# Two-layer network: RWKV, S5 and sparse-attention mixers, cross-attention and FFN

A Trainium2 kernel in Tile, and a series of changes to it. Each change is traced through the code, then its result is given.

Each layer computes its input projections, runs three mixers (`rwkv`, `s5`, `nsa`), gates and sums them through the up-projections, and then applies cross-attention and the FFN. Weights stream by `nc.sync` DMA into `raw` tiles and are split into a high and a low float32r part, so that `mm3` forms each product from three matmuls. Python generators emit the code: `drive` advances the main one and the side mixers in turn, and the dictionary `st` keeps a consumer from being written before its producer. PSUM is shared by tag `mm` with `MM` = 3 slots and tag `px` with five; SBUF working tiles come from size classes such as `b2`, `b4` and `b8` and from named tags such as `th`. The scheduler derives all semaphores from the tile accesses and lets a tile wait until a slot of its tag is released.

## The inputs

The reference program's inputs, by name, type and shape:

~~~text
x: float32 [1, 256, 1024]
mem: float32 [1, 256, 1024]
norm_gains: float32 [2, 6, 1024]
mem_norm: float32 [2, 1024]
w_in: float32 [2, 1024, 5656]
nsa_cmp_pos_k: float32 [2, 32, 64]
nsa_cmp_pos_v: float32 [2, 32, 64]
nsa_ck_w1: float32 [2, 2048, 256]
nsa_ck_w2: float32 [2, 256, 64]
nsa_cv_w1: float32 [2, 2048, 256]
nsa_cv_w2: float32 [2, 256, 64]
rwkv_mu: float32 [2, 1024]
rwkv_w0: float32 [2, 256]
rwkv_w2: float32 [2, 64, 256]
rwkv_a0: float32 [2, 256]
rwkv_a2: float32 [2, 64, 256]
rwkv_g2: float32 [2, 128, 256]
rwkv_k_k: float32 [2, 256]
rwkv_k_a: float32 [2, 256]
rwkv_r_k: float32 [2, 4, 64]
rwkv_ln_w: float32 [2, 256]
rwkv_ln_b: float32 [2, 256]
s5_lam_re: float32 [2, 16, 64]
s5_lam_im: float32 [2, 16, 64]
s5_log_dt: float32 [2, 16]
s5_b_re: float32 [2, 16, 64, 16]
s5_b_im: float32 [2, 16, 64, 16]
s5_c_re: float32 [2, 16, 16, 64]
s5_c_im: float32 [2, 16, 16, 64]
s5_d: float32 [2, 16, 16]
s5_w_glu: float32 [2, 256, 256]
w_up_nsa: float32 [2, 512, 1024]
w_up_rwkv: float32 [2, 256, 1024]
w_up_s5: float32 [2, 256, 1024]
w_out: float32 [2, 1024, 1024]
xa_w_q: float32 [2, 1024, 256]
xa_w_k: float32 [2, 1024, 256]
xa_w_v: float32 [2, 1024, 256]
xa_w_o: float32 [2, 256, 1024]
ffn_w_gate: float32 [2, 1024, 2816]
ffn_w_up: float32 [2, 1024, 2816]
ffn_w_down: float32 [2, 2816, 1024]
~~~

## The kernel

This version passes the check below. Parts that the changes do not touch are left out, as marked.

~~~python
import math
from contextlib import ExitStack
import numpy as np
import concourse.bass as bass
import concourse.tile as tile
from concourse import mybir
F = mybir.dt.float32
R = mybir.dt.float32r
I32 = mybir.dt.int32
AF = mybir.ActivationFunctionType
OP = mybir.AluOpType
AX = mybir.AxisListType
PSUM = bass.MemoryType.PSUM
RT = (1, 1, 1)
L = 2
D = 1024
S = 256
P = 128
KT = D // P
MM = 3
DFF = 2816
NF = DFF // P
CDEC = math.exp(-0.5)
SCALE = 64 ** -0.5
NEG = -1e30
EPS = 1e-6
LN_EPS = 64e-5
CONST_COLS = {}
def _consts():
    p = np.arange(P)
    parts = []
    def add(name, a):
        a = np.asarray(a, np.float32).reshape(P, -1)
        CONST_COLS[name] = (sum(x.shape[1] for x in parts), a.shape[1])
        parts.append(a)
    add("I", np.eye(P))
    add("blk", (p[:, None] // 64 == p[None, :] // 64))
    add("blk2", (p[:, None] // 64 == np.arange(2)[None, :]))
    s = p % 64
    t = np.arange(64)
    add("mlp", np.stack([s[:, None] < t[None, :], s[:, None] <= t[None, :]], 1))
    add("m0T", (s[:, None] == t[None, :] - 1) & (t[None, :] % 2 == 1))
    add("I64", s[:, None] == t[None, :])
    for i in range(1, 6):
        b = 1 << i
        add(f"mx{i}", (s[:, None] // (2 * b) == t[None, :] // (2 * b)) & (s[:, None] % (2 * b) >= b)
            & (t[None, :] % (2 * b) < b))
    add("rst", np.broadcast_to((np.arange(S) % 64 != 0)[None, :], (P, S)))
    add("cau", np.where(t[None, :] <= s[:, None], 0.0, NEG))
    tok = 64 * np.arange(4)[None, :] + s[:, None]
    ok = (16 * np.arange(16) + 31)[None, None, :] <= tok[:, :, None]
    ok[:, :, 15] = False
    add("cmpm", np.broadcast_to(np.where(ok, 0.0, NEG)[:, :, None, :], (P, 4, 2, 16)))
    add("rowm", tok >= 31)
    add("I4", p[:, None] % 32 == np.arange(32)[None, :])
    sel = np.zeros((P, 2, P))
    for h in range(4):
        sel[h, h // 2, 64 * (h % 2):64 * (h % 2) + 64] = 1
    add("sel", sel)
    inv = (np.float32(1.0) / (np.float32(10000.0) ** (np.arange(0, 64, 2, dtype=np.float32) / np.float32(64)))).astype(np.float32)
    ang = (np.arange(S, dtype=np.float32)[:, None] * inv[None, :]).astype(np.float32).astype(np.float64)
    c = np.cos(ang).reshape(2, P, 32).transpose(1, 0, 2)
    sn = np.sin(ang).reshape(2, P, 32).transpose(1, 0, 2)
    add("cc", np.concatenate([c, c], -1))
    add("ss", np.concatenate([-sn, sn], -1))
    return np.ascontiguousarray(np.concatenate(parts, 1))
CONSTS = _consts()
COLS = {}
# ... lines 69 to 72 left out
        def add(name, a):
            COLS[name] = (sum(x.shape[1] for x in parts), a.shape[1])
            parts.append(a)
# ... lines 76 to 91 left out
MATS = {}
def _mats(v):
    out = []
    for l in range(L):
        parts = []
        def add(name, a):
            a = a.reshape(P, -1)
            MATS[name] = (sum(x.shape[1] for x in parts), a.shape[1])
            parts.append(a)
# ... lines 101 to 104 left out
        for n in ("re", "im"):
            b = v["s5_b_" + n][l]
            B = np.zeros((4, 2, 16, 2, 2, 64), np.float32)
            C = np.zeros((2, 64, 8, 2, 16), np.float32)
# ... lines 109 to 118 left out
def _ctiles(w):
    l, k, n = w.shape
    return w.reshape(l, k // P, P, n // P, P).transpose(0, 3, 2, 1, 4).reshape(l, n // P, P, k)
def _rows(w):
    l, k, n = w.shape
    return w.reshape(l, k // P, P, n).transpose(0, 2, 1, 3)
U = 1024
Z_ORDER = (6, 7, 2, 3, 0, 1, 4, 5, 8, 9)
KV2 = ((0, 3), (3, 6), (6, 8))
UNITS = {}
def _weights(v):
    parts = []
    def add(name, a):
        l, n, _, k = a.shape
        UNITS[name] = (sum(x.shape[1] for x in parts), n, k)
        if k < U:
            a = np.concatenate([a, np.zeros((l, n, P, U - k), a.dtype)], -1)
        parts.append(a)
    def rows(w, per):
        r = _rows(w)
        l, _, k, n = r.shape
        return r.reshape(l, P, k // per, per * n).transpose(0, 2, 1, 3)
    w = v["w_in"]
    o_kv, o_ng, o_rw, o_s5, o_mg = 512, 1280, 1304, 2328, 2584
    add("q", rows(w[:, :, :512], 2))
    add("rs", _ctiles(w[:, :, o_rw:o_mg])[:, list(Z_ORDER)])
    add("kv1", rows(w[:, :, 512:1024], 2))
    r = _rows(w[:, :, 1024:1304])
    r = np.concatenate([r, np.zeros((L, P, 1, 280), r.dtype)], 2)
    add("kv2", r.reshape(L, P, 3, 840).transpose(0, 2, 1, 3))
    mg = _ctiles(w[:, :, o_mg:])
    add("mg", mg[:, 8:])
    un = v["w_up_nsa"].reshape(L, 2, 4, 64, D).transpose(0, 2, 1, 3, 4).reshape(L, 512, D)
    up = _ctiles(np.concatenate([un, v["w_up_rwkv"], v["w_up_s5"]], 1))
    add("up", np.stack([mg[:, :8], up], 2).reshape(L, 16, P, U))
    add("wo", np.concatenate([rows(v["w_out"][:, :, :512], 2), rows(v["w_out"][:, :, 512:], 2)], 1))
    add("xk", _ctiles(v["xa_w_k"]))
    add("xv", rows(v["xa_w_v"], 4))
    add("xq", rows(v["xa_w_q"], 4))
    add("xo", rows(v["xa_w_o"], 1))
    fg, fu = v["ffn_w_gate"], v["ffn_w_up"]
    add("guf", rows(np.concatenate([fg[:, :, :256], fu[:, :, :256]], 2), 2))
    add("gu", np.stack([_ctiles(fg[:, :, 256:]), _ctiles(fu[:, :, 256:])], 2).reshape(L, 2 * NF - 4, P, U))
    add("wd", v["ffn_w_down"].reshape(L, NF, P, D))
    a = np.concatenate(parts, 1)
    return a
def layout(v):
    a = {"consts": CONSTS, "cols": _cols(v), "mats": _mats(v), "w": _weights(v)}
    a["x"] = v["x"].reshape(S, D)
    a["mem"] = v["mem"].reshape(S, D)
    a["gains"] = v["norm_gains"]
    a["w1"] = np.stack([_rows(v["nsa_ck_w1"]), _rows(v["nsa_cv_w1"])], 1)
    return {k: np.ascontiguousarray(x) for k, x in a.items()}
def body(tc, t, dbg):
    nc = tc.nc
    V, A, G, PE = nc.vector, nc.scalar, nc.gpsimd, nc.tensor
    V, A, G, PE = (WRAP(e) if WRAP else e for e in (V, A, G, PE))
    def phz(s):
        PHASE[0] = s
    ctx = ExitStack()
    const = ctx.enter_context(tc.tile_pool(name="const", bufs=1))
    wp = ctx.enter_context(tc.tile_pool(name="wp", bufs=2))
    ap = ctx.enter_context(tc.tile_pool(name="ap", bufs=1))
    pp = ctx.enter_context(tc.tile_pool(name="pp", bufs=1, space=PSUM))
    RAWS, AHEAD = 3, 3
    uid = [0]
    BUFS = {"tiny": 20, "b1": 12, "b2": 19, "b4": 6, "b8": 4}
    def nm(s):
        uid[0] += 1
        return f"{s}_{uid[0]}"
    def sb(shape, dt=F, tag=None, bufs=None):
        n = 1
        for s_ in shape[1:]:
            n *= s_
        if tag is None:
            for k_, w_ in (("tiny", 64), ("b1", 256), ("b2", 512), ("b4", 1024), ("b8", 2048)):
                if n <= w_:
                    tag = k_
                    break
            bufs = BUFS[tag]
        return ap.tile(list(shape), dt, tag=tag, name=nm(tag), bufs=bufs or 1)
    def ps(shape=(P, 512), tag="px", bufs=8 - MM, dt=F):
        return pp.tile(list(shape), dt, tag=tag, name=nm(tag), bufs=bufs)
    def dump(name, a):
        if name in dbg:
            nc.sync.dma_start(dbg[name], a)
    ident = const.tile([P, P], F, name="ident")
# ... lines 206 to 210 left out
    cst = const.tile([P, CONSTS.shape[1] - P], F, name="cst")
    C = {k_: cst[:, o - P:o - P + n] for k_, (o, n) in CONST_COLS.items() if k_ != "I"}
    def tr(out, in_):
        k = in_.shape[0]
        n = 1
        p0 = 0
        PE.transpose(out, in_, ident[:k, :k])
    def split(dst_h, dst_l, src, eng=V):
        A.activation(dst_h, src, AF.Copy)
        eng.tensor_tensor(dst_l, src, dst_h.bitcast(F), op=OP.subtract)
    class Weights:
        def __init__(self, order):
            self.todo = order
            self.raw = []
            self.ready = []
            self.n = self.m = 0
            self.engs = [V]
        def load(self, d):
            while self.n < len(self.todo) and len(self.raw) < d:
                l, u, k = self.todo[self.n]
                raw = wp.tile([P, U], F, tag="raw", name=nm("raw"), bufs=RAWS)
                nc.sync.dma_start(raw[:, :k], t["w"][l, u, :, :k])
                self.raw.append((raw, k))
                self.n += 1
        def ahead(self, d):
            while len(self.ready) < d:
                self.load(1)
                if not self.raw:
                    return
                raw, k = self.raw.pop(0)
                h = wp.tile([P, U], R, tag="wh", name=nm("wh"), bufs=AHEAD + 1)
                lo = wp.tile([P, U], R, tag="wl", name=nm("wl"), bufs=AHEAD + 1)
                split(h[:, :k], lo[:, :k], raw[:, :k], self.engs[self.m % len(self.engs)])
                self.ready.append((h, lo))
                self.m += 1
        def get(self):
            self.ahead(1)
            w = self.ready.pop(0)
            self.ahead(AHEAD)
            self.load(RAWS)
            return w
        def cols(self):
            return tuple(a.rearrange("p (a b) -> p a b", b=P) for a in self.get())
        def rows(self, per, n):
            h, lo = self.get()
            return [(h[:, q * n:(q + 1) * n], lo[:, q * n:(q + 1) * n]) for q in range(per)]
    def mm3(out, lh, ll, rh, rl, start, stop):
        PE.matmul(out, lh, rh, start=start, stop=False)
        PE.matmul(out, lh, rl, start=False, stop=False)
        PE.matmul(out, ll, rh, start=False, stop=stop)
    def wstat(out, w, xT, nk=KT, k0=0, start=True, stop=True):
        for k in range(nk):
            mm3(out, w[0][:, k0 + k, :], w[1][:, k0 + k, :], xT[0][:, k, :], xT[1][:, k, :],
                start and k == 0, stop and k == nk - 1)
    def rsqrt(h, n):
        i = sb([P, n], I32)
        V.tensor_scalar(i, h.bitcast(I32), -0.5, -554214945.0, op0=OP.mult, op1=OP.add)
        y = i.bitcast(F)
        for it in range(3):
            q = sb([P, n])
            if n == 1:
                V.scalar_tensor_tensor(q, y, h, y, op0=OP.mult, op1=OP.mult)
            else:
                V.tensor_tensor(q, y, y, op=OP.mult)
                V.tensor_tensor(q, q, h, op=OP.mult)
            y2 = sb([P, n])
            V.scalar_tensor_tensor(y2, q, -1.5, y, op0=OP.add, op1=OP.mult)
            y = y2
        return y
    def rstd_of(sq, n=1, inv=1.0 / D, eps=EPS):
        h = sb([P, n])
        V.tensor_scalar(h, sq, 0.5 * inv, 0.5 * eps, op0=OP.mult, op1=OP.add)
        return rsqrt(h, n)
    def scaled(x):
        y = sb([P, D])
        a = sb([P, 1])
        A.activation(y, x, AF.Square, accum_out=a)
        V.tensor_scalar(y, x, rstd_of(a), None, op0=OP.mult)
        return y
    class NormT:
        def __init__(self, g):
            self.g = g
            self.h, self.l = sb([P, KT, S], R), sb([P, KT, S], R)
            self.hl = self.h, self.l
            self.r = [None, None]
        def tile(self, i, x):
            sl = slice(i * P, (i + 1) * P)
            g = self.g
            for k in range(0, KT, 4):
                pt = ps([P, 4, P])
                for kk in range(4):
                    tr(pt[:, kk], x[:, (k + kk) * P:(k + kk + 1) * P])
                for kk in range(4):
                    n = k + kk
                    A.activation(self.h[:, n, sl], pt[:, kk], AF.Copy, scale=g[:, n:n + 1])
                    V.scalar_tensor_tensor(self.l[:, n, sl], pt[:, kk], g[:, n:n + 1],
                                           self.h[:, n, sl].bitcast(F), op0=OP.mult, op1=OP.subtract)
        def stat(self, i, x):
            a = sb([P, 1])
            A.activation(sb([P, D]), x, AF.Square, accum_out=a)
            self.r[i] = sb([P, 1], F, "rstd", 6)
            V.tensor_copy(self.r[i], rstd_of(a))
        def row(self):
            pt = ps([P, S])
            for i in range(2):
                PE.matmul(pt[:, i * P:(i + 1) * P], self.r[i].to_broadcast([P, P]), ident, start=True, stop=True)
            self.R = sb([P, S], F, "row", 1)
            A.activation(self.R, pt, AF.Copy)
    class Post:
        def __init__(self, x, g):
            self.x, self.g, self.yg, self.a = x, g, sb([P, D]), sb([P, 2])
            self.junk = sb([P, 512])
        def half(self, i, y):
            sl = slice(i * 512, (i + 1) * 512)
            A.activation(self.junk, y, AF.Square, accum_out=self.a[:, i:i + 1])
            V.tensor_mul(self.yg[:, sl], y, self.g[:, sl])
        def end(self):
            s1 = sb([P, 1])
            V.tensor_add(s1, self.a[:, 0:1], self.a[:, 1:2])
            r = rstd_of(s1)
            for i in range(2):
                sl = slice(i * 512, (i + 1) * 512)
                V.scalar_tensor_tensor(self.x[:, sl], self.yg[:, sl], r, self.x[:, sl], op0=OP.mult, op1=OP.add)
    def gain_row(l, n):
        g = sb([P, D])
        src = t["gains"][l, n]
        nc.scalar.dma_start(g, bass.AP(tensor=src.tensor, offset=src.offset, ap=[[0, P], [1, D]]))
        return g
    def gstt(out, a, sc, b, op0, op1):
        u = sb([P] + list(out.shape[1:]))
        G.tensor_scalar(u, a, sc, None, op0=op0)
        G.tensor_tensor(out, u, b, op=op1)
    def exp_small(x, n):
        k = lambda: sb([P, n])
        xc, kf, r = k(), k(), k()
        G.tensor_scalar(xc, x, -104.0, 89.0, op0=OP.max, op1=OP.min)
# ... lines 347 to 370 left out
    def params(l):
        cols = sb([P, t["cols"].shape[2]], F, "cols", 2)
        nc.scalar.dma_start(cols, t["cols"][l])
        mats = sb([P, t["mats"].shape[2]], F, "mats", 1)
        c = {k_: cols[:, o:o + n] for k_, (o, n) in COLS.items()}
        m = {k_: mats[:, o:o + n] for k_, (o, n) in MATS.items()}
        m["all"] = mats
        return c, m
    def load_mats(l, m):
        nc.scalar.dma_start(m["all"], t["mats"][l])
    def rwkv(st, c, m):
# ... lines 382 to 396 left out
        for j in range(2):
            PE.matmul(pw[:, j], m["wa2"][0:64, j * P:(j + 1) * P], wa[0:64], start=True, stop=True)
        for j in range(2):
            PE.matmul(pa[:, j], m["wa2"][64:128, j * P:(j + 1) * P], wa[64:128], start=True, stop=True)
        for j in range(2):
            PE.matmul(pg[:, j], m["g2"][:, j * P:(j + 1) * P], sg, start=True, stop=True)
        sw = sb([P, 2, S])
        ta = sb([P, 2, S])
        g = sb([P, 2, S])
        for j in range(2):
            A.activation(sw[:, j], pw[:, j], AF.Tanh, scale=0.5, bias=half[:, j:j + 1])
        for j in range(2):
            A.activation(ta[:, j], pa[:, j], AF.Tanh, scale=0.5, bias=half[:, 2 + j:3 + j])
        A.activation(g, pg, AF.Copy)
        V.tensor_scalar(sw, sw, 1.0, None, op0=OP.add)
        cs = sb([P, 2, S])
        for j in range(2):
            V.tensor_tensor_scan(cs[:, j], C["rst"], sw[:, j], 0.0, op0=OP.mult, op1=OP.add)
        dt = sb([P, 2, 4, 65], F, "dt", 1)
        G.memset(dt[:, :, :, 0:1], 1.0)
        cs4 = cs.rearrange("p j (c t) -> p j c t", t=64)
        for j in range(2):
            A.activation(dt[:, j, :, 1:65], cs4[:, j], AF.Exp, scale=-0.5 * CDEC)
        di = sb([P, 2, 4, 64])
        A.activation(di, cs4, AF.Exp, scale=0.5 * CDEC)
        while st["nz"] < 4:
            yield
        sq = sb([P, 2, S])
        for j in range(2):
            A.activation(sq[:, j], k[:, j], AF.Square, scale=c["k_k"][:, j:j + 1])
        km = sb([P, 2, S])
        for j in range(2):
            V.tensor_scalar(km[:, j], ta[:, j], half[:, 4 + j:5 + j], half[:, 6 + j:7 + j], op0=OP.mult, op1=OP.add)
        V.tensor_mul(km, km, k)
        yield
# ... lines 432 to 454 left out
        AR = sb([P, 2, 4, 2, 64])
# ... lines 456 to 466 left out
        HQ = (slice(0, 64), slice(64, 128))
        LK = sb([P, 2, 8, 2, 64])
        LP, KM = LK[:, 0], LK[:, 1]
        def prods(src, dst):
            for j in range(2):
                pl = ps([P, 4, 2, 64])
                for c_ in range(4):
                    for q in HQ:
                        PE.matmul(pl[q, c_].rearrange("p a b -> p (a b)"), src[q, j, c_],
                                  AR[q, j, c_].rearrange("p a b -> p (a b)"), start=True, stop=True)
                V.tensor_mul(dst[:, 4 * j:4 * j + 4].rearrange("p u a b -> p u (a b)"),
                             pl.rearrange("p u a b -> p u (a b)"),
                             C["mlp"][:, None, :].to_broadcast([P, 4, P]))
# ... lines 480 to 486 left out
        def extra():
            prods(kt_, KM)
            yield
            while st["nz"] < 8:
                yield
            TM = []
            for src in (bt, kt_, v.rearrange("p j (c t) -> p j c t", t=64)):
                pt = ps([P, 2, 2, P])
                for j in range(2):
                    for i in range(2):
                        tr(pt[:, j, i], src[:, j, 2 * i:2 * i + 2].rearrange("p c t -> p (c t)"))
                o = sb([P, 8, 64])
                o5 = o.rearrange("p (j i c) k -> p j i c k", j=2, i=2)
                for hp in range(2):
                    for cp in range(2):
                        if hp == cp:
                            A.activation(o5[HQ[hp], :, :, cp], pt[HQ[cp], :, :, HQ[hp]], AF.Copy)
                        else:
                            V.tensor_copy(o5[HQ[hp], :, :, cp], pt[HQ[cp], :, :, HQ[hp]])
                TM.append(o)
                yield
            st["tm"] = TM
            bo = sb([P, 2, S])
            for j in range(2):
                V.scalar_tensor_tensor(bo[:, j], r[:, j], c["r_k"][:, j:j + 1], km[:, j], op0=OP.mult, op1=OP.mult)
            yield
            pbo = ps([P, 2, S])
            PE.matmul(pbo.rearrange("p j t -> p (j t)"), C["blk"], bo.rearrange("p j t -> p (j t)"),
                      start=True, stop=True)
            V.tensor_mul(bo, pbo, v)
            st["bo"] = bo
            yield
        ex = extra()
        od = lambda a, lv: a.rearrange("p u (m two b) -> p u m two b", two=2, b=1 << lv)[:, :, :, 1, :]
        for lv in range(1, 6):
            px = ps([P, 8, 64])
            for u in range(8):
                for q in HQ:
                    PE.matmul(px[q, u], LP[q, u, 0, :], Tn[q, u], start=True, stop=True)
            X = sb([P, 8, 64])
            V.tensor_mul(X, px, bc(C[f"mx{lv}"], 64))
            next(ex, None)
            yield
            pq = ps([P, 8, 32])
            for u in range(8):
                for q in HQ:
                    PE.matmul(pq[q, u], X[q, u], od(Tt, lv)[q, u], start=True, stop=True)
            V.tensor_add(od(Tt, lv), od(Tt, lv), pq.rearrange("p u (m b) -> p u m b", b=1 << lv))
            if lv < 5:
                V.transpose(Tn, Tt)
            next(ex, None)
            yield
        for _ in ex:
# ... lines 540 to 543 left out
        JQ = [(j, q) for j in range(2) for q in HQ]
# ... lines 545 to 615 left out
    def s5_params(st, c, m):
# ... lines 617 to 668 left out
        CC = sb([P, 3, 8, 32], F, "CC", 1)
# ... lines 670 to 699 left out
        st["s5p"] = mag, CC, (E0, W)
    def cmul(eng, o0, o1, x0, x1, c_, s_, shape):
        u, w = sb(shape), sb(shape)
        eng.tensor_tensor(o0, x0, c_, op=OP.mult)
        eng.tensor_tensor(u, x1, s_, op=OP.mult)
        eng.tensor_tensor(o0, o0, u, op=OP.subtract)
        eng.tensor_tensor(o1, x1, c_, op=OP.mult)
        eng.tensor_tensor(w, x0, s_, op=OP.mult)
        eng.tensor_tensor(o1, o1, w, op=OP.add)
    def s5(l, st, c, m):
# ... lines 710 to 712 left out
        def table(j):
            Ej = sb([P, 2, S])
            E0, W = E
            bE = lambda i: E0[:, i, j][:, None, :].to_broadcast([P, 8, 32])
            bW = lambda i: W[:, i, j][:, :, None].to_broadcast([P, 8, 32])
            e4 = Ej.rearrange("p i (a b) -> p i a b", b=32)
            cmul(G, e4[:, 0], e4[:, 1], bE(0), bE(1), bW(0), bW(1), [P, 8, 32])
            return Ej
        tables = [table(0)]
        while st["nz"] < 10:
            yield
        u = st["u5"]
        Bre = m["Bre"].rearrange("p (j s) -> p j s", s=P)
        Bim = m["Bim"].rearrange("p (j s) -> p j s", s=P)
        pyy = ps([P, 2, S])
        for j in range(8):
            q = slice(32 * (j % 4), 32 * (j % 4) + 32)
            J = j // 4
            pb = ps([P, 2, S])
            PE.matmul(pb[:, 0], Bre[q, J], u[q, J], start=True, stop=True)
            PE.matmul(pb[:, 1], Bim[q, J], u[q, J], start=True, stop=True)
            Ej = tables.pop()
            if j < 7:
                tables.append(table(j + 1))
            Es = lambda i: Ej[:, i, :]
            m1, m2 = sb([P, 2, S]), sb([P, 2, S])
            V.tensor_mul(m1, pb, Ej)
            V.tensor_mul(m2[:, 0], pb[:, 1], Es(0))
            V.tensor_mul(m2[:, 1], pb[:, 0], Es(1))
            V.tensor_add(m1[:, 0], m1[:, 0], m1[:, 1])
            V.tensor_sub(m2[:, 0], m2[:, 0], m2[:, 1])
            xx = sb([P, 2, S])
            mb = mag[:, j:j + 1].to_broadcast([P, S])
            V.tensor_tensor_scan(xx[:, 0], mb, m1[:, 0], 0.0, op0=OP.mult, op1=OP.add)
            V.tensor_tensor_scan(xx[:, 1], mb, m2[:, 0], 0.0, op0=OP.mult, op1=OP.add)
# ... lines 748 to 776 left out
    def gelu2(x, shape):
        t1, t2 = sb(shape), sb(shape)
        A.activation(t1, x, AF.Square)
        V.tensor_scalar(t1, t1, 0.044715, 1.0, op0=OP.mult, op1=OP.add)
        V.tensor_mul(t1, t1, x)
        A.activation(t2, t1, AF.Tanh, scale=math.sqrt(2 / math.pi))
        o = sb(shape)
        V.scalar_tensor_tensor(o, t2, 1.0, x, op0=OP.add, op1=OP.mult)
        return o
    def rope(src, shape, cc, ss, view):
        a, b = sb([P] + shape + [64]), sb([P] + shape + [64])
        w = lambda t_, n: t_[(slice(None),) + (None,) * len(shape)].to_broadcast([P] + shape + [n])
        G.tensor_tensor(a, src, w(cc, 64), op=OP.mult)
        G.tensor_tensor(b[..., 0:32], src[..., 32:64], w(ss[:, 0:32], 32), op=OP.mult)
        G.tensor_tensor(b[..., 32:64], src[..., 0:32], w(ss[:, 32:64], 32), op=OP.mult)
        G.tensor_tensor(view, a, b, op=OP.add)
    def rope_tables():
        return (C[n].rearrange("p (i d) -> p i d", i=2) for n in ("cc", "ss"))
# ... lines 795 to 810 left out
    def q_rope(st, i):
        cc, ss = rope_tables()
        a, b = st["qu"][i]
        rope(a, [4, 2], cc[:, i], ss[:, i], b)
        if i:
            st["q"] = list(zip(*st["qu"]))
    def kv_part(st, nT):
        cc, ss = rope_tables()
        def rows(cnt, per, elems):
            pq = [ps(tag="mm", bufs=MM), ps(tag="mm", bufs=MM)]
            k = 0
            for u in range(cnt):
                for wh, wl in W.rows(per, elems):
                    if k < KT:
                        for i in range(2):
                            sl = slice(i * P, (i + 1) * P)
                            mm3(pq[i][:, :elems], nT.h[:, k, sl], nT.l[:, k, sl], wh, wl, k == 0, k == KT - 1)
                    k += 1
                yield pq
# ... lines 830 to 832 left out
        VS = sb([P, 2, 2, P])
# ... lines 834 to 861 left out
    def nsa(l, st, c, m):
# ... lines 863 to 865 left out
        GQ = (slice(0, 64), slice(64, 128))
# ... lines 867 to 886 left out
        for kv in range(2):
# ... lines 888 to 890 left out
            FF = sb([P, 16, 2, 16])
            G.memset(FF[:, :, :, 15:16], 0.0)
            pos = c["posk" if kv == 0 else "posv"]
            for g in range(2):
                q = slice(g * 64, g * 64 + 64)
                T = sb([P, S])
# ... lines 897 to 912 left out
        for kv in range(2):
            for ht in range(2):
                PE.matmul(phT[:, kv, ht], H4[:, kv, ht], C["I4"], start=True, stop=True)
        hx = sb([P, 2, 2, 32])
        V.tensor_copy(hx, phT)
        GH = gelu2(hx, [P, 2, 2, 32])
# ... lines 919 to 921 left out
        cvw2 = m["cvw2"].rearrange("p (h d) -> p h d", d=64)
        pc = ps([P, 16 + 128])
        for g in range(2):
            for ht in range(2):
                PE.matmul(pc[g * 64:g * 64 + 64, 0:16], ckw2[:, ht], GH[:, 0, ht, g * 16:g * 16 + 16],
                          start=ht == 0, stop=ht == 1)
        for g in range(2):
            for ht in range(2):
                PE.matmul(pc[0:16, 16 + g * 64:16 + g * 64 + 64], GH[:, 1, ht, g * 16:g * 16 + 16], cvw2[:, ht],
                          start=ht == 0, stop=ht == 1)
        kcT = sb([P, 16])
        vc = sb([16, P])
        A.activation(kcT, pc[:, 0:16], AF.Copy, scale=0.5)
        A.activation(vc, pc[0:16, 16:144], AF.Copy, scale=0.5)
        while "gt" not in st:
            yield
        kr, VS, gt = st["kr"], st["VS"], st["gt"]
        pt = ps([P, 2, S])
        for br in range(2):
# ... lines 941 to 943 left out
        for g in range(2):
            kh, kl = sb([P, 2, S], R), sb([P, 2, S], R)
            for rows in GQ:
                A.activation(kh[rows], pt[GQ[g]], AF.Copy)
                V.tensor_tensor(kl[rows], pt[GQ[g]], kh[rows].bitcast(F), op=OP.subtract)
            Ks.append((kh, kl))
        yield
        pS = [ps([P, 4, 2, 16]) for _ in range(2)]
        for ch in range(4):
            for r2 in range(2):
                for g in range(2):
                    PE.matmul(pS[g][:, ch, r2], qT[GQ[g], ch, 2 * r2:2 * r2 + 2].rearrange("p a b -> p (a b)"),
                              kcT[GQ[g]], start=True, stop=True)
        Pc = sb([P, 16, 16])
        Pc4 = Pc.rearrange("p (c r g) n -> p c r g n", r=2, g=2)
        for g in range(2):
            V.scalar_tensor_tensor(Pc4[:, :, :, g], pS[g], SCALE,
                                   C["cmpm"].rearrange("p (c r n) -> p c r n", r=2, n=16), op0=OP.mult, op1=OP.add)
        mx = sb([P, 16])
        V.tensor_reduce(mx, Pc, axis=AX.X, op=OP.max)
        V.tensor_tensor(Pc, Pc, mx[:, :, None].to_broadcast([P, 16, 16]), op=OP.subtract)
        A.activation(Pc, Pc, AF.Exp)
        sm = sb([P, 16])
        V.tensor_reduce(sm, Pc, axis=AX.X, op=OP.add)
        V.reciprocal(sm, sm)
        V.tensor_tensor(sm.rearrange("p (a b) -> p a b", b=4), sm.rearrange("p (a b) -> p a b", b=4),
                        C["rowm"][:, :, None].to_broadcast([P, 4, 4]), op=OP.mult)
        sm4 = sm.rearrange("p (c r g) -> p c r g", r=2, g=2)
        V.tensor_tensor(sm4, sm4, gt[:, :, :, :, 0], op=OP.mult)
        V.tensor_tensor(Pc, Pc, sm[:, :, None].to_broadcast([P, 16, 16]), op=OP.mult)
        yield
        y_h, y_l = sb([P, 4, S], R), sb([P, 4, S], R)
        by_g = lambda a, g: a.rearrange("p (r g) q -> p r g q", g=2)[:, :, g]
        def scores(ch, br):
            nk = 64 * (ch + 1)
            PP = sb([P, 4, S])
            mx, sm = sb([P, 4]), sb([P, 4])
            for r2 in range(2):
                pS = ps([P, 2, S])
# ... lines 983 to 1005 left out
        for n, (ch, br) in enumerate(steps):
            PP = nxt
# ... lines 1008 to 1030 left out
            if br == 0:
                py = ps([P, 4, 64])
                for g in range(2):
                    PE.matmul(py[GQ[g]], vc[0:15, GQ[g]], by_g(PcT[0:15], g), start=True, stop=False)
            for kb, (w, pT) in enumerate(pTs):
                for g in range(2):
                    PE.matmul(py[GQ[g]], VS[0:w, kb, br, GQ[g]], by_g(pT[0:w], g), start=False,
                              stop=br == 1 and kb == nb - 1)
            if br == 1:
                sl = slice(ch * 64, ch * 64 + 64)
                A.activation(y_h[:, :, sl], py, AF.Copy)
                V.tensor_sub(y_l[:, :, sl], py, y_h[:, :, sl].bitcast(F))
            yield
        st["yn"] = y_h, y_l
    order = []
    def units(l, *names):
        for n in names:
            o, cnt, k = UNITS[n]
            order.extend((l, o + i, k) for i in range(cnt))
    for l in range(L):
        units(l, *(("q", "rs") if l else ("rs", "q")), "kv1", "kv2")
        units(l, "mg", "up", "wo", "xk", "xq", "xv", "xo", "guf", "gu", "wd")
    W = Weights(order)
    def drive(main, sides):
        live = True
        while live or sides:
            if live:
                live = next(main, "end") != "end"
            for i, (n, s_) in enumerate(list(sides)):
                PHASE[0] = s_.__name__
                for _ in range(n if live else 1):
                    if next(s_, "end") == "end":
                        sides.remove((n, s_))
                        break
            PHASE[0] = "main"
    def mixer_main(l, st, nT, c):
# ... lines 1067 to 1090 left out
        if l == 0:
            w = [x_ for u in range(4) for x_ in W.rows(2, 512)]
            for i in range(2):
                yield from q_tile(st, nT, w, i)
                q_rope(st, i)
        W.engs = [V]
        for _ in kv_part(st, nT):
            yield
            phz("qkv")
        th = {}
        def gate(i):
            w = W.cols()
            pm = ps([P, S], tag="mm", bufs=MM)
            for hf in range(2):
                phz("mg")
                wstat(pm, (w[0][:, 4 * hf:4 * hf + 4], w[1][:, 4 * hf:4 * hf + 4]),
                      (hT[0][:, 4 * hf:4 * hf + 4], hT[1][:, 4 * hf:4 * hf + 4]), 4, 0, hf == 0, hf == 1)
                yield
            th[i] = sb([P, S], F, "th", 17)
            if i < 8:
                V.tensor_mul(th[i], pm, Rb)
            else:
                A.activation(th[i], pm, AF.Copy)
                G.tensor_tensor(th[i], th[i], Rb, op=OP.mult)
            A.activation(th[i], th[i], AF.Tanh, scale=0.5)
        for i in range(16):
            yield from gate(8 + i)
        mh, ml = sb([P, KT, S], R), sb([P, KT, S], R)
        st["mt"] = mh, ml
        def keep():
            st["mT"] = yield from mem_norm(c)
        mem = keep()
        for i in range(8):
            yield from gate(i)
            if i in (2, 3, 4):
                next(mem, None)
            w = W.cols()
            acc = []
            for b, k0, nk, y in ((1, 4, 2, "yr"), (2, 6, 2, "y5"), (0, 0, 4, "yn")):
                while y not in st:
                    yield
                phz("up")
                pm = ps([P, S], tag="mm", bufs=MM)
                wstat(pm, w, st[y], nk, k0)
                o = sb([P, S], F)
                V.scalar_tensor_tensor(o, th[8 * b + i], 1.0, pm, op0=OP.add, op1=OP.mult)
                acc.append(o)
            V.tensor_add(acc[0], acc[0], acc[1])
            V.tensor_add(acc[0], acc[0], acc[2])
            A.activation(mh[:, i], acc[0], AF.Copy, scale=0.5)
            V.scalar_tensor_tensor(ml[:, i], acc[0], 0.5, mh[:, i].bitcast(F), op0=OP.mult, op1=OP.subtract)
            yield
    def mem_norm(c):
        phz("mem")
        x_ = []
        for i in range(2):
            x_.append(sb([P, D]))
            nc.sync.dma_start(x_[i], t["mem"][i * P:(i + 1) * P])
        mT = NormT(c["gm"])
        for i in range(2):
            y = scaled(x_[i])
            yield
            phz("mem")
            mT.tile(i, y)
        return mT.hl
    def mem_k(mT, kx, j):
        phz("mem")
        pm = ps([P, S], tag="mm", bufs=MM)
        wstat(pm, W.cols(), mT)
        A.activation(kx[:, j], pm, AF.Copy)
    def mem_v(mT, vx):
        pv = [ps(tag="mm", bufs=MM) for _ in range(2)]
        k = 0
        for u in range(2):
            phz("mem")
            for wh, wl in W.rows(4, 256):
                for i in range(2):
                    sl = slice(i * P, (i + 1) * P)
                    mm3(pv[i][:, :256], mT[0][:, k, sl], mT[1][:, k, sl], wh, wl, k == 0, k == KT - 1)
                k += 1
            if u == 0:
                yield
        for i in range(2):
            A.activation(vx[:, i], pv[i][:, :256], AF.Copy)
    def tile_of(i):
        return slice(i * P, (i + 1) * P)
    def run(g, n=None):
        while n is None or n > 0:
            if next(g, "end") == "end":
                return
            n = None if n is None else n - 1
    def enter(nT, i):
        nT.tile(i, xt[i])
        nT.stat(i, xt[i])
    def cross(l, i, nT, n4, wq, wo, g, kx, vx):
        phz(f"xa_{l}")
        sl = tile_of(i)
        r = nT.r[i]
        pq = ps([P, 256], tag="mm", bufs=MM)
        for k in range(KT):
            mm3(pq, nT.h[:, k, sl], nT.l[:, k, sl], *wq[k], k == 0, k == KT - 1)
        qx = sb([P, 2, P])
# ... lines 1193 to 1205 left out
        PX = sb([P, 4, S])
# ... lines 1207 to 1273 left out
    for l in range(L):
# ... lines 1275 to 1289 left out
        for k in range(KT):
            if k % 2 == 0:
                us = W.rows(2, 512)
            wh, wl = us[k % 2]
            for i in range(2):
                sl = tile_of(i)
                mm3(yps[i][0], mh[:, k, sl], ml[:, k, sl], wh, wl, k == 0, k == KT - 1)
        for i in range(2):
            po[i].half(0, yps[i][0])
        W.engs = [G]
        us = [w for u in range(4) for w in W.rows(2, 512)]
        for i in range(2):
            sl = tile_of(i)
            for k in range(KT):
                phz(f"wout_{l}")
                mm3(yps[i][1], mh[:, k, sl], ml[:, k, sl], *us[k], k == 0, k == KT - 1)
            po[i].half(1, yps[i][1])
            po[i].end()
        g = gain_row(l, 3)
        mem_k(mT, kx, 0)
        phz(f"norm2_{l}")
        enter(nT, 0)
        mem_k(mT, kx, 1)
        wq = [x_ for u in range(2) for x_ in W.rows(4, 256)]
        n4 = NormT(c["g4"])
        wo = []
        xa = [cross(l, i, nT, n4, wq, wo, g, kx, vx) for i in range(2)]
        mv = mem_v(mT, vx)
        run(xa[0], 2)
        run(mv, 1)
        run(xa[0], 1)
        phz(f"norm2_{l}")
        enter(nT, 1)
        run(xa[1], 2)
        run(mv)
        run(xa[0], 1)
        run(xa[1], 1)
        wo.extend(W.rows(1, D)[0] for _ in range(2))
        run(xa[0], 2)
        run(xa[1], 3)
        run(xa[0])
        nT = n4
        hT = nT.hl
        fa = [sb([P, 2, S])]
        if l + 1 < L:
            W.engs = [V]
        wf = [x_ for u in range(4) for x_ in W.rows(2, 512)]
        for i in range(2):
            sl = tile_of(i)
            pg = ps(tag="mm", bufs=MM)
            for k in range(KT):
                phz(f"ffn_{l}")
                mm3(pg, nT.h[:, k, sl], nT.l[:, k, sl], *wf[k], k == 0, k == KT - 1)
                if i == 0 and k == KT - 1:
                    run(xa[1])
            phz(f"ffn_{l}")
            s_ = sb([P, 256])
            A.activation(s_, pg[:, 0:256], AF.Silu, scale=nT.r[i])
            V.scalar_tensor_tensor(s_, pg[:, 256:512], nT.r[i], s_, op0=OP.mult, op1=OP.mult)
            fa.append(s_)
        W.engs = [V] if l + 1 < L else [V, G]
# ... lines 1351 to 1389 left out
        LAST = 4
# ... lines 1391 to 1407 left out
        def last(i, hf, held=held, yps=yps, po=po):
            sl = tile_of(i)
            cs_ = slice(hf * 512, (hf + 1) * 512)
            for k_, (wh, wl), h_, l_ in held:
                mm3(yps[i][hf], h_[:, k_ % 2, sl], l_[:, k_ % 2, sl], wh[:, cs_], wl[:, cs_], False, k_ == NF - 1)
            po[i].half(hf, yps[i][hf])
# ... lines 1414 to 1425 left out
            def finish(nT=nT, last=last, po=po):
                last(1, 0)
                last(1, 1)
                po[1].end()
                phz(f"norm0_{l+1}")
                enter(nT, 0)
                run(q_tile(st, nT, w, 0, lambda: enter(nT, 1)))
            c, m, st = c1, m1, st1
    ctx.close()
DEBUG = {}
WRAP = None
PHASE = [""]
def kernel(**inputs):
# ... lines 1439 to 1442 left out
    t = {k: nc.dram_tensor("in_" + k, a.shape, mybir.dt.from_np(a.dtype), kind="ExternalInput").ap()
         for k, a in arrays.items()}
    t["out"] = nc.dram_tensor("out_0_dram", (S, D), F, kind="ExternalOutput").ap()
    dbg = {k: nc.dram_tensor("dbg_" + k, s, F, kind="ExternalOutput").ap() for k, s in DEBUG.items()}
# ... lines 1447 to 1451 left out
~~~

## The check

Each version is built for the chip and then run in the instruction-level simulator with its race detector on. The run must end, and the outputs must be finite and agree with the reference within bounds. A version can fail by a data race (a PSUM bank conflict among them), a semaphore race, a deadlock, NaN or inf, wrong values, a read of memory that it has not written, or a refusal by the build. The simulator fills memory that was never written with NaN and refuses most reads of bytes that still belong to an earlier tile. Tile gives a tile its slot at its first write; tiles of one tag take their slots in the order in which the code first writes them, while other ready work may be reordered; a deadlock over slots is found when the kernel is built.

## Change 1, to the kernel above

~~~diff
--- before.py
+++ after.py
@@ -17,6 +17,7 @@
 S = 256
 P = 128
 KT = D // P
+NG0 = 4
 MM = 3
 DFF = 2816
 NF = DFF // P
@@ -150,7 +151,11 @@
     add("mg", mg[:, 8:])
     un = v["w_up_nsa"].reshape(L, 2, 4, 64, D).transpose(0, 2, 1, 3, 4).reshape(L, 512, D)
     up = _ctiles(np.concatenate([un, v["w_up_rwkv"], v["w_up_s5"]], 1))
-    add("up", np.stack([mg[:, :8], up], 2).reshape(L, 16, P, U))
+    up = up.reshape(L, 4, 2, P, 2, U // 2).transpose(4, 0, 1, 3, 2, 5).reshape(2, L, 4, P, U)
+    add("up1", up[1])
+    add("mg0", mg[:, :NG0])
+    add("mg1", mg[:, NG0:8])
+    add("up0", up[0])
     add("wo", np.concatenate([rows(v["w_out"][:, :, :512], 2), rows(v["w_out"][:, :, 512:], 2)], 1))
     add("xk", _ctiles(v["xa_w_k"]))
     add("xv", rows(v["xa_w_v"], 4))
@@ -1049,7 +1054,7 @@
             order.extend((l, o + i, k) for i in range(cnt))
     for l in range(L):
         units(l, *(("q", "rs") if l else ("rs", "q")), "kv1", "kv2")
-        units(l, "mg", "up", "wo", "xk", "xq", "xv", "xo", "guf", "gu", "wd")
+        units(l, "mg", "mg0", "up1", "mg1", "up0", "wo", "xk", "xq", "xv", "xo", "guf", "gu", "wd")
     W = Weights(order)
     def drive(main, sides):
         live = True
@@ -1106,7 +1111,7 @@
                 wstat(pm, (w[0][:, 4 * hf:4 * hf + 4], w[1][:, 4 * hf:4 * hf + 4]),
                       (hT[0][:, 4 * hf:4 * hf + 4], hT[1][:, 4 * hf:4 * hf + 4]), 4, 0, hf == 0, hf == 1)
                 yield
-            th[i] = sb([P, S], F, "th", 17)
+            th[i] = sb([P, S], F, "th", 16 + NG0)
             if i < 8:
                 V.tensor_mul(th[i], pm, Rb)
             else:
@@ -1115,30 +1120,39 @@
             A.activation(th[i], th[i], AF.Tanh, scale=0.5)
         for i in range(16):
             yield from gate(8 + i)
-        mh, ml = sb([P, KT, S], R), sb([P, KT, S], R)
-        st["mt"] = mh, ml
+        for i in range(NG0):
+            yield from gate(i)
+        def up(w, i, b, k0, nk, y):
+            while y not in st:
+                yield
+            phz("up")
+            pm = ps([P, S], tag="mm", bufs=MM)
+            wstat(pm, w, st[y], nk, k0)
+            o = th[8 * b + i]
+            V.scalar_tensor_tensor(o, o, 1.0, pm, op0=OP.add, op1=OP.mult)
+        half = lambda w, n: tuple(a[:, 4 * n:4 * n + 4] for a in w)
+        for i in range(8):
+            if i % 2 == 0:
+                w = W.cols()
+            yield from up(half(w, i % 2), i, 1, 0, 2, "yr")
+            yield from up(half(w, i % 2), i, 2, 2, 2, "y5")
+            G.tensor_add(th[8 + i], th[8 + i], th[16 + i])
+            yield
         def keep():
             st["mT"] = yield from mem_norm(c)
         mem = keep()
+        for i in range(NG0, 8):
+            yield from gate(i)
+        run(mem, 3)
+        mh, ml = sb([P, KT, S], R), sb([P, KT, S], R)
+        st["mt"] = mh, ml
         for i in range(8):
-            yield from gate(i)
-            if i in (2, 3, 4):
-                next(mem, None)
-            w = W.cols()
-            acc = []
-            for b, k0, nk, y in ((1, 4, 2, "yr"), (2, 6, 2, "y5"), (0, 0, 4, "yn")):
-                while y not in st:
-                    yield
-                phz("up")
-                pm = ps([P, S], tag="mm", bufs=MM)
-                wstat(pm, w, st[y], nk, k0)
-                o = sb([P, S], F)
-                V.scalar_tensor_tensor(o, th[8 * b + i], 1.0, pm, op0=OP.add, op1=OP.mult)
-                acc.append(o)
-            V.tensor_add(acc[0], acc[0], acc[1])
-            V.tensor_add(acc[0], acc[0], acc[2])
-            A.activation(mh[:, i], acc[0], AF.Copy, scale=0.5)
-            V.scalar_tensor_tensor(ml[:, i], acc[0], 0.5, mh[:, i].bitcast(F), op0=OP.mult, op1=OP.subtract)
+            if i % 2 == 0:
+                w = W.cols()
+            yield from up(half(w, i % 2), i, 0, 0, 4, "yn")
+            V.tensor_add(th[i], th[i], th[8 + i])
+            A.activation(mh[:, i], th[i], AF.Copy, scale=0.5)
+            V.scalar_tensor_tensor(ml[:, i], th[i], 0.5, mh[:, i].bitcast(F), op0=OP.mult, op1=OP.subtract)
             yield
     def mem_norm(c):
         phz("mem")
~~~

The change splits the `up` weights into `up1` and `up0`, computes the first `NG0` gates earlier, and combines the three branches in place in the `th` tiles. Two things are to be checked: whether the order of units and the column halves read by `up` match the repacked weights, and whether the `NG0 + 16` slots of `th` suffice until `G.tensor_add` frees the tiles of `th[16 + i]`.

`up` leaves `_ctiles` as eight column tiles of eight row tiles each: 0 to 3 hold `un`, 4 and 5 `w_up_rwkv`, 6 and 7 `w_up_s5`. The `transpose(4, 0, 1, 3, 2, 5)` puts row tiles 4 to 7 of columns `2u` and `2u + 1` side by side in unit `u` of `up1`, and row tiles 0 to 3 in `up0`. `half(w, i % 2)` picks the four row tiles of column `i`; `k0` 0 and 2 meet "yr" and "y5", and in `up0` all four meet "yn". `W.cols()` is called for 16 gates, 4 gates, 4 `up1` units, 4 gates and 4 `up0` units, which is the order in `units`.

Tag `th` has `16 + NG0` = 20 slots. Gates 8 to 23 and 0 to 3 write exactly 20 tiles, so every `pm` before the `up1` loop is read and its `mm` slot returns. The eight `G.tensor_add` calls are the last readers of `th[16]` to `th[23]`. They return eight slots, and gates 4 to 7 take four, leaving 16 tiles live for the last loop.

Verdict: it passes the check.

Result: the version passed the check.

## Change 2, on top of change 1

~~~diff
--- before.py
+++ after.py
@@ -18,6 +18,7 @@
 P = 128
 KT = D // P
 NG0 = 4
+NB = 2
 MM = 3
 DFF = 2816
 NF = DFF // P
@@ -51,7 +52,7 @@
     tok = 64 * np.arange(4)[None, :] + s[:, None]
     ok = (16 * np.arange(16) + 31)[None, None, :] <= tok[:, :, None]
     ok[:, :, 15] = False
-    add("cmpm", np.broadcast_to(np.where(ok, 0.0, NEG)[:, :, None, :], (P, 4, 2, 16)))
+    add("cmpm", np.broadcast_to(np.where(ok, 0.0, NEG)[:, :, None, :], (P, 4, 4, 16)))
     add("rowm", tok >= 31)
     add("I4", p[:, None] % 32 == np.arange(32)[None, :])
     sel = np.zeros((P, 2, P))
@@ -418,7 +419,7 @@
         for j in range(2):
             V.tensor_tensor_scan(cs[:, j], C["rst"], sw[:, j], 0.0, op0=OP.mult, op1=OP.add)
         dt = sb([P, 2, 4, 65], F, "dt", 1)
-        G.memset(dt[:, :, :, 0:1], 1.0)
+        V.memset(dt[:, :, :, 0:1], 1.0)
         cs4 = cs.rearrange("p j (c t) -> p j c t", t=64)
         for j in range(2):
             A.activation(dt[:, j, :, 1:65], cs4[:, j], AF.Exp, scale=-0.5 * CDEC)
@@ -522,14 +523,19 @@
             st["bo"] = bo
             yield
         ex = extra()
-        od = lambda a, lv: a.rearrange("p u (m two b) -> p u m two b", two=2, b=1 << lv)[:, :, :, 1, :]
+        blocks = lambda a, lv, n: a.rearrange("p u (m two b) -> p u m two b", two=2, b=1 << lv)[:, :, :, n, :]
+        od = lambda a, lv: blocks(a, lv, 1)
         for lv in range(1, 6):
-            px = ps([P, 8, 64])
+            X = sb([P, 8, 64])
+            V.memset(od(X, lv), 0.0)
+            px = ps([P, 8, 32])
             for u in range(8):
                 for q in HQ:
-                    PE.matmul(px[q, u], LP[q, u, 0, :], Tn[q, u], start=True, stop=True)
-            X = sb([P, 8, 64])
-            V.tensor_mul(X, px, bc(C[f"mx{lv}"], 64))
+                    PE.matmul(px[q, u], LP[q, u, 0, :], blocks(Tn, lv, 0)[q, u], start=True, stop=True)
+            b = 1 << lv
+            mask = C[f"mx{lv}"].rearrange("p (m two b) -> p m two b", two=2, b=b)[:, :, 0, :]
+            V.tensor_mul(blocks(X, lv, 0), px.rearrange("p u (m b) -> p u m b", b=b),
+                         mask[:, None].to_broadcast([P, 8, 32 // b, b]))
             next(ex, None)
             yield
             pq = ps([P, 8, 32])
@@ -733,9 +739,13 @@
         for j in range(8):
             q = slice(32 * (j % 4), 32 * (j % 4) + 32)
             J = j // 4
-            pb = ps([P, 2, S])
-            PE.matmul(pb[:, 0], Bre[q, J], u[q, J], start=True, stop=True)
-            PE.matmul(pb[:, 1], Bim[q, J], u[q, J], start=True, stop=True)
+            if j % NB == 0:
+                pbs = [ps([P, 2, S]) for _ in range(NB)]
+                for i, B in enumerate((Bre, Bim)):
+                    for n in range(NB):
+                        q_ = slice(32 * ((j + n) % 4), 32 * ((j + n) % 4) + 32)
+                        PE.matmul(pbs[n][:, i], B[q_, J], u[q_, J], start=True, stop=True)
+            pb = pbs[j % NB]
             Ej = tables.pop()
             if j < 7:
                 tables.append(table(j + 1))
@@ -934,9 +944,11 @@
             for ht in range(2):
                 PE.matmul(pc[0:16, 16 + g * 64:16 + g * 64 + 64], GH[:, 1, ht, g * 16:g * 16 + 16], cvw2[:, ht],
                           start=ht == 0, stop=ht == 1)
-        kcT = sb([P, 16])
+        kcT = sb([P, 2, 16])
+        G.memset(kcT, 0.0)
         vc = sb([16, P])
-        A.activation(kcT, pc[:, 0:16], AF.Copy, scale=0.5)
+        for g in range(2):
+            A.activation(kcT[GQ[g], g], pc[GQ[g], 0:16], AF.Copy, scale=0.5)
         A.activation(vc, pc[0:16, 16:144], AF.Copy, scale=0.5)
         while "gt" not in st:
             yield
@@ -953,17 +965,14 @@
                 V.tensor_tensor(kl[rows], pt[GQ[g]], kh[rows].bitcast(F), op=OP.subtract)
             Ks.append((kh, kl))
         yield
-        pS = [ps([P, 4, 2, 16]) for _ in range(2)]
+        pS = ps([P, 4, 2, 32])
         for ch in range(4):
             for r2 in range(2):
-                for g in range(2):
-                    PE.matmul(pS[g][:, ch, r2], qT[GQ[g], ch, 2 * r2:2 * r2 + 2].rearrange("p a b -> p (a b)"),
-                              kcT[GQ[g]], start=True, stop=True)
+                PE.matmul(pS[:, ch, r2], qT[:, ch, 2 * r2:2 * r2 + 2].rearrange("p a b -> p (a b)"),
+                          kcT.rearrange("p g n -> p (g n)"), start=True, stop=True)
         Pc = sb([P, 16, 16])
-        Pc4 = Pc.rearrange("p (c r g) n -> p c r g n", r=2, g=2)
-        for g in range(2):
-            V.scalar_tensor_tensor(Pc4[:, :, :, g], pS[g], SCALE,
-                                   C["cmpm"].rearrange("p (c r n) -> p c r n", r=2, n=16), op0=OP.mult, op1=OP.add)
+        V.scalar_tensor_tensor(Pc.rearrange("p a b -> p (a b)"), pS.rearrange("p c r n -> p (c r n)"), SCALE,
+                               C["cmpm"], op0=OP.mult, op1=OP.add)
         mx = sb([P, 16])
         V.tensor_reduce(mx, Pc, axis=AX.X, op=OP.max)
         V.tensor_tensor(Pc, Pc, mx[:, :, None].to_broadcast([P, 16, 16]), op=OP.subtract)
@@ -1111,7 +1120,7 @@
                 wstat(pm, (w[0][:, 4 * hf:4 * hf + 4], w[1][:, 4 * hf:4 * hf + 4]),
                       (hT[0][:, 4 * hf:4 * hf + 4], hT[1][:, 4 * hf:4 * hf + 4]), 4, 0, hf == 0, hf == 1)
                 yield
-            th[i] = sb([P, S], F, "th", 16 + NG0)
+            th[i] = sb([P, S], F, "th", 17)
             if i < 8:
                 V.tensor_mul(th[i], pm, Rb)
             else:
~~~

The change narrows the inverse's products to half blocks, issues the `s5` matmuls in pairs, merges the compressed scores into one `pS`, and gives tag `th` 17 slots. Two things are to be checked: whether every byte of `X` is written before the `pq` matmuls read it, and whether the gates emitted before the first `G.tensor_add` can all obtain `th` slots without blocking the work that frees one.

`V.memset(od(X, lv), 0.0)` writes the odd blocks of `1 << lv` columns, and the `V.tensor_mul` into `blocks(X, lv, 0)` writes the even ones. For each `u` that is 32 + 32 of 64 columns, and both lines stand above the `pq` matmuls, so `X` is fully written.

Gates 8 to 23 take 16 slots of `th` and gate 0 takes the 17th. All 17 tiles are read again later. The first to end is `th[16]`, at `G.tensor_add(th[8 + i], th[8 + i], th[16 + i])` with `i` = 0, which stands below gates 1 to 3 and needs both `up` products.

Gate 1's `V.tensor_mul(th[i], pm, Rb)` finds no slot, so its `pm` stays unread in one of the three `mm` slots. Gates 2 and 3 need later `th` tiles, and their `pm` tiles hold the other two. The next `mm` tile in code order is the `pm` of `up` for "yr". It waits for a gate to read its `pm`, the gate waits for a `th` slot, the slot waits for the addition, and the addition waits for this `pm`. None of these can move.

Verdict: it deadlocks.

Result: the version deadlocked.

~~~text
DeadlockException: Deadlock detected!
Tile th_670_3178 (needed by I-3179, InstTensorTensor from kernel.py::1125) is waiting for a slot of tag 'th' of pool 'ap' (bufs=17); all of that tag's slots are held by th_410_1801, th_434_1903, th_466_2060, th_495_2197, th_519_2317, th_548_2450, th_571_2571, th_583_2646, th_600_2738, th_614_2822, th_631_2914, th_640_2969, th_645_3004, th_650_3039, th_655_3074, th_660_3109, th_665_3144.
Tile mm_684_3255 (needed by I-3256, InstMatmult from kernel.py::264) is waiting for a slot of tag 'mm' of pool 'pp' (bufs=3); all of that tag's slots are held by mm_669_3153, mm_674_3187, mm_679_3221.
Tile wh_688_3289 (needed by I-3291, InstActivation from kernel.py::225) is waiting for a slot of tag 'wh' of pool 'wp' (bufs=4); all of that tag's slots are held by wh_666_3147, wh_671_3181, wh_676_3215, wh_681_3249.
[cut]
~~~

## Change 3, on top of change 1

~~~diff
--- before.py
+++ after.py
@@ -17,7 +17,6 @@
 S = 256
 P = 128
 KT = D // P
-NG0 = 4
 MM = 3
 DFF = 2816
 NF = DFF // P
@@ -153,8 +152,7 @@
     up = _ctiles(np.concatenate([un, v["w_up_rwkv"], v["w_up_s5"]], 1))
     up = up.reshape(L, 4, 2, P, 2, U // 2).transpose(4, 0, 1, 3, 2, 5).reshape(2, L, 4, P, U)
     add("up1", up[1])
-    add("mg0", mg[:, :NG0])
-    add("mg1", mg[:, NG0:8])
+    add("mg0", mg[:, :8])
     add("up0", up[0])
     add("wo", np.concatenate([rows(v["w_out"][:, :, :512], 2), rows(v["w_out"][:, :, 512:], 2)], 1))
     add("xk", _ctiles(v["xa_w_k"]))
@@ -1054,7 +1052,7 @@
             order.extend((l, o + i, k) for i in range(cnt))
     for l in range(L):
         units(l, *(("q", "rs") if l else ("rs", "q")), "kv1", "kv2")
-        units(l, "mg", "mg0", "up1", "mg1", "up0", "wo", "xk", "xq", "xv", "xo", "guf", "gu", "wd")
+        units(l, "mg", "up1", "mg0", "up0", "wo", "xk", "xq", "xv", "xo", "guf", "gu", "wd")
     W = Weights(order)
     def drive(main, sides):
         live = True
@@ -1111,7 +1109,7 @@
                 wstat(pm, (w[0][:, 4 * hf:4 * hf + 4], w[1][:, 4 * hf:4 * hf + 4]),
                       (hT[0][:, 4 * hf:4 * hf + 4], hT[1][:, 4 * hf:4 * hf + 4]), 4, 0, hf == 0, hf == 1)
                 yield
-            th[i] = sb([P, S], F, "th", 16 + NG0)
+            th[i] = sb([P, S], F, "th", 16)
             if i < 8:
                 V.tensor_mul(th[i], pm, Rb)
             else:
@@ -1120,8 +1118,6 @@
             A.activation(th[i], th[i], AF.Tanh, scale=0.5)
         for i in range(16):
             yield from gate(8 + i)
-        for i in range(NG0):
-            yield from gate(i)
         def up(w, i, b, k0, nk, y):
             while y not in st:
                 yield
@@ -1136,14 +1132,15 @@
                 w = W.cols()
             yield from up(half(w, i % 2), i, 1, 0, 2, "yr")
             yield from up(half(w, i % 2), i, 2, 2, 2, "y5")
-            G.tensor_add(th[8 + i], th[8 + i], th[16 + i])
+            V.tensor_add(th[8 + i], th[8 + i], th[16 + i])
             yield
         def keep():
             st["mT"] = yield from mem_norm(c)
         mem = keep()
-        for i in range(NG0, 8):
+        for i in range(8):
             yield from gate(i)
-        run(mem, 3)
+            if i in (3, 4, 5):
+                next(mem, None)
         mh, ml = sb([P, KT, S], R), sb([P, KT, S], R)
         st["mt"] = mh, ml
         for i in range(8):
~~~

The change places all eight of the first gates behind the `up1` loop, gives tag `th` 16 slots, moves an addition to `V`, and spreads the memory norm over three gate iterations. Two things are to be checked: whether eight `th` tiles are released by work that precedes the writes of `th[0]` to `th[7]`, and whether `mem` sets `st["mT"]` in three steps with `b8` slots available for its tiles.

Gates 8 to 23 write 16 `th` tiles and fill the 16 slots. The `up1` loop below them takes no new one, because `o = th[8 * b + i]` is updated in place. `V.tensor_add(th[8 + i], th[8 + i], th[16 + i])` is the last reader of `th[16 + i]`, so eight passes return eight slots, and gates 0 to 7 write eight tiles. The `mm` tiles of that loop come before those gates' in code order, so a waiting gate holds no `mm` slot that an addition needs. Units are consumed as 16, 4, 8 and 4, the order `mg`, `up1`, `mg0`, `up0`.

`mem_norm` yields once in each of two passes. The call after gate 3 ends at the first yield, the one after gate 4 at the second, and the one after gate 5 returns `mT.hl`, so `keep` sets `st["mT"]`. `mT.h` and `mT.l` have 2048 columns and fall to `b8` with four slots; first written in the second step, they stand beside the two of `hT`. `mh` and `ml` are first written below gate 7, after these gates' last read of `hT`.

Verdict: it passes the check.

Result: the version passed the check.
